# A change to a kernel

A Trainium2 kernel in Tile for eight cores. Each change is traced through the code before it is run; then its result is given, and at the end why.

## The inputs

From the reference program:

~~~python
D_MODEL = 1024
BATCH = 1
SEQ = 1024
DEPTH = 1
CHUNK = 64
D_MIX = D_MODEL
SWA_HEADS = 8
SWA_KV_HEADS = 2
SWA_HEAD_DIM = 64
SWA_GROUP = SWA_HEADS // SWA_KV_HEADS
SWA_WIDTH = SWA_HEADS * SWA_HEAD_DIM
SWA_KV_WIDTH = SWA_KV_HEADS * SWA_HEAD_DIM
WINDOW = 128
WINDOW_CHUNKS = WINDOW // CHUNK
GLA_HEADS = 4
GLA_KEY_DIM = 64
GLA_VAL_DIM = 128
GLA_K_WIDTH = GLA_HEADS * GLA_KEY_DIM
GLA_V_WIDTH = GLA_HEADS * GLA_VAL_DIM
GLA_GATE_RANK = 16
GLA_TAU = 16.0
N_EXPERTS = 32
TOP_K = 4
D_FF_EXPERT = D_MODEL
SWIGLU_LIMIT = 7.0
SWIGLU_ALPHA = 1.702
EXPERT_BLOCK = 128
EPS = 1e-6
IN_SPLITS = (SWA_WIDTH, SWA_KV_WIDTH, SWA_KV_WIDTH, GLA_K_WIDTH, GLA_K_WIDTH, GLA_V_WIDTH, GLA_GATE_RANK, GLA_V_WIDTH)
D_IN_PROJ = sum(IN_SPLITS)
kernel_name = "hymba_gla_swa_sink_moe_adaln_block"
_drawn_inputs = setup_float32
def setup_float32(seed: int = 0) -> dict:
    key = jax.random.key(0)
    ks = jax.random.split(key, 24)
    L, D, E, F = DEPTH, D_MODEL, N_EXPERTS, D_FF_EXPERT
    def nrm(k, shape, scale):
        return jax.random.normal(k, shape, jnp.float32) * scale
    return {
        "x": nrm(ks[0], (BATCH, SEQ, D), 1.0),
        "c": nrm(ks[1], (BATCH, D), 1.0),
        "norm1_g": 1.0 + nrm(ks[2], (L, D), 0.05),
        "w_ada": nrm(ks[3], (L, D, 6 * D), 0.5 * D ** -0.5),
        "b_ada": nrm(ks[4], (L, 6 * D), 0.02),
        "w_in": nrm(ks[5], (L, D, D_IN_PROJ), D ** -0.5),
        "q_norm_g": 1.0 + nrm(ks[6], (L, SWA_HEAD_DIM), 0.05),
        "k_norm_g": 1.0 + nrm(ks[7], (L, SWA_HEAD_DIM), 0.05),
        "sinks": nrm(ks[8], (L, SWA_HEADS), 0.5),
        "w_gla_gate2": nrm(ks[9], (L, GLA_GATE_RANK, GLA_K_WIDTH), GLA_GATE_RANK ** -0.5),
        "b_gla_gate": nrm(ks[10], (L, GLA_K_WIDTH), 0.1),
        "gla_norm_g": 1.0 + nrm(ks[11], (L, GLA_VAL_DIM), 0.05),
        "w_out": nrm(ks[12], (L, D_MIX, D), D_MIX ** -0.5),
        "norm2_g": 1.0 + nrm(ks[13], (L, D), 0.05),
        "w_router": nrm(ks[14], (L, D, E), D ** -0.5),
        "b_router": nrm(ks[15], (L, E), 0.01),
        "w_gate": nrm(ks[16], (L, E, D, F), D ** -0.5),
        "b_gate": nrm(ks[17], (L, E, F), 0.02),
        "w_up": nrm(ks[18], (L, E, D, F), D ** -0.5),
        "b_up": nrm(ks[19], (L, E, F), 0.02),
        "w_down": nrm(ks[20], (L, E, F, D), F ** -0.5),
        "b_down": nrm(ks[21], (L, E, D), 0.02),
    }
def setup_float32(seed=0):
    import zlib
    import numpy as np
    out = dict(_drawn_inputs(seed))
    spreads = {}
    factors = {'norm1_g': 2.822,
     'q_norm_g': 7.469,
     'k_norm_g': 8.0,
     'sinks': 8.0,
     'b_gla_gate': 4.481,
     'gla_norm_g': 3.776,
     'b_router': 24.985,
     'b_gate': 34.066,
     'b_up': 47.561,
     'b_down': 34.093,
     'norm2_g': 3.872}
    for name, (base, spread) in spreads.items():
        noise = np.random.default_rng([zlib.crc32(name.encode()), seed]).standard_normal(out[name].shape)
        drawn = base * np.exp(spread * noise) if base else spread * noise
        out[name] = __import__('jax').numpy.asarray(drawn.astype(out[name].dtype))
    for name, factor in factors.items():
        out[name] = (out[name] * factor).astype(out[name].dtype)
    return out
def setup_inputs():
    return {k: jnp.asarray(v).astype(jnp.bfloat16) for k, v in setup_float32(0).items()}
~~~

## The kernel

This version passes the check below. Parts that the changes do not touch are left out, as marked.

~~~python
import contextlib
import numpy as np
import ml_dtypes
from concourse import mybir
import concourse.bass as bass
from concourse.libnrt import PhysicalAddress, get_dma_mask_from_physical
from concourse.replica_groups import logical_to_physical_core_id
A3 = ("core_a", "core_b", "hbm")
G8 = [list(range(8))]
BF = mybir.dt.bfloat16
F32 = mybir.dt.float32
U32 = mybir.dt.uint32
ALU = mybir.AluOpType
ACT = mybir.ActivationFunctionType
AX = mybir.AxisListType
EPS = 1e-6
NEG = -1.0e9
WSLOTS = 7
def input_shard_spec():
    return {
        "w_gate": (None, A3, None, None),
        "w_up": (None, A3, None, None),
        "w_down": (None, A3, None, None),
        "b_gate": (None, A3, None),
        "b_up": (None, A3, None),
    }
def _consts():
    i = np.arange(128)
    s, t = i[:, None], i[None, :]
    same = (s // 64) == (t // 64)
    ident = np.eye(128)
    ustrict = (s < t) * 1.0
    ones = np.ones((128, 128))
    cmask = (same & (s <= t)) * 1.0
    lf = (s <= t) * 1.0
# ... lines 36 to 40 left out
    x2 = (1.0 - lf) / 16
    x3 = np.where(t >= 64, lc, (same & (s > t)) * 1.0) / 16
    o16 = np.ones((128, 128)) / 16
    iota = np.tile(np.arange(256)[None, :], (128, 1))
# ... lines 45 to 49 left out
    tok[:, :, :, 2] = 1.0
    cols = [ident, ustrict, ones, cmask, d1, x1, x2, x3, o16, iota, dist, tok.reshape(128, -1)]
    offs, o = [], 0
    for c in cols:
        offs.append(o)
        o += c.shape[1]
    cb = np.concatenate(cols, 1).astype(ml_dtypes.bfloat16)
    pidc = np.zeros((8, 128, 32), np.float32)
    for c in range(8):
        pidc[c, :, 0:8] = (np.arange(8) < c)[None, :]
        pidc[c, :, 8:16] = 1.0 - pidc[c, :, 0:8]
        if c == 0:
            pidc[c, :64, 16] = NEG
        for st in range(2):
            pidc[c, :, 17 + st] = st * 128 + i
    return cb, offs, pidc
def kernel(tc, ins, outs):
    nc = tc.nc
    out = outs[0]
    V, S, T, P, Y = nc.vector, nc.scalar, nc.tensor, nc.gpsimd, nc.sync
    cb_np, offs, pidc_np = _consts()
    cb_d = nc.inline_tensor(cb_np, name="cb_const")
    pidc_d = nc.inline_tensor(pidc_np, name="pid_const")
    sy = nc.sync.partition_id()
    with (
        tc.sbuf_pool(name="sb", bufs=1) as sb,
        tc.sbuf_pool(name="wp", bufs=1) as wp,
        tc.psum_pool(name="ps", bufs=1) as ps,
        tc.tile_pool(name="dr", bufs=1, space=bass.MemoryType.DRAM) as dr,
        contextlib.ExitStack() as stk,
    ):
        s1ctx = contextlib.ExitStack()
        s1 = s1ctx.enter_context(tc.sbuf_pool(name="s1", bufs=1))
        def pst(shape, dt=F32):
            return ps.tile(shape, dt, name="pb", tag="pb", bufs=8)
        S.preload_act_table_set("natural_log_exp_and_others")
        x_sb = sb.tile([128, 1024], BF, name="x_sb")
        xh = s1.tile([64, 1024], BF, name="xh", tag="xhPb")
        cb = sb.tile([128, cb_np.shape[1]], BF, name="cb")
        pidc = sb.tile([128, 32], F32, name="pidc")
        c_sb = s1.tile([128, 8], BF, name="c_sb")
        Y.dma_start(out=c_sb[:], in_=ins["c"][0].rearrange("(p k) -> p k", p=128))
        stream = []
        def after(i_, dep):
            tc.add_manual_dep(i_.ins, dep.ins.name,
                              mybir.DependencyInfo(mybir.DependencyClass.Sync, mybir.DependencyReason.DATA),
                              reason="order")
            return i_
        def wload(dst, src):
            i_ = Y.dma_start(out=dst, in_=src)
            if len(stream) >= 5:
                after(i_, stream[-5])
            stream.append(i_)
        def wl8(t, src, lo, hi, n=8):
            m = 8 // n
            for h in range(n):
                wload(t[:, h * m:h * m + m, lo:hi], src[:, h * m:h * m + m, :])
        def wtile():
            return wp.tile([128, 8, 1024], BF, name="wt", tag="wt", bufs=WSLOTS)
# ... lines 109 to 113 left out
        Y.dma_start(out=x_sb[:], in_=ins["x"][0][bass.ds(sy * 128, 128), :])
        Y.dma_start(out=cb[:, 0:ncst], in_=cb_d[:, 0:ncst])
        Y.dma_start(out=xh[:], in_=ins["x"][0][bass.ds((sy * 128 + 960) % 1024, 64), :])
        rows = s1.tile([64, 128], BF, name="rows")
        Y.dma_start(out=rows[0:48, :], in_=r128(ins["b_ada"][:, :]))
        Y.dma_start(out=rows[48:56, :], in_=r128(ins["norm1_g"][:, :]))
        Y.dma_start(out=rows[56:64, :], in_=r128(ins["norm2_g"][:, :]))
        rowsB = s1.tile([67, 128], BF, name="rowsB")
        rv = sb.tile([1, 296], BF, name="rv")
        bdn = sb.tile([32, 1024], BF, name="bdn")
        w2g = s1.tile([16, 256], BF, name="w2g")
        wr = sb.tile([128, 8, 32], BF, name="wr")
        Y.dma_start(out=w2g[:], in_=ins["w_gla_gate2"][0])
        Y.dma_start(out=rv[:, 40:296], in_=ins["b_gla_gate"][:, :])
# ... lines 128 to 132 left out
        Y.dma_start(out=rv[:, 0:8], in_=ins["sinks"][:, :])
        Y.dma_start(out=rv[:, 8:40], in_=ins["b_router"][:, :])
        Y.dma_start(out=pidc[:], in_=pidc_d[bass.ds(sy, 1)].rearrange("a p f -> (a p) f"))
# ... lines 136 to 138 left out
        Y.dma_start(out=cb[:, ncst:], in_=cb_d[:, ncst:])
        Y.dma_start(out=rowsB[64:65, :], in_=ins["gla_norm_g"][:, :])
        for (r_, nm) in ((65, "q_norm_g"), (66, "k_norm_g")):
            Y.dma_start(out=rowsB[r_:r_ + 1, :].rearrange("a (g d) -> a g d", g=2),
                        in_=ins[nm][:, :].unsqueeze(1).broadcast_to([1, 2, 64]))
        Y.dma_start(out=rowsB[0:32, :], in_=r128(ins["b_gate"][0]))
        Y.dma_start(out=rowsB[32:64, :], in_=r128(ins["b_up"][0]))
        Y.dma_start(out=wr[:], in_=ins["w_router"][0].rearrange("(k p) e -> p k e", p=128))
        wO = wtile()
        wl8(wO, ins["w_out"][0].rearrange("(k p) f -> p k f", p=128), 0, 1024, 8)
        Y.dma_start(out=bdn[:], in_=ins["b_down"][0])
        ident = cb[:, offs[0]:offs[0] + 128]
        ustr = cb[:, offs[1]:offs[1] + 128]
        ones = cb[:, offs[2]:offs[2] + 128]
# ... lines 153 to 157 left out
        sc_t = s1.tile([128, 8], F32, name="sc_t")
        V.tensor_scalar(sc_t[:], c_sb[:], -80.0, None, ALU.max)
        S.activation(sc_t[:], sc_t[:], ACT.Exp, scale=-1.0)
        sc_h = s1.tile([128, 8], F32, name="sc_h")
        V.tensor_scalar(sc_h[:], sc_t[:], 1.0, None, ALU.add)
        V.reciprocal(sc_h[:], sc_h[:])
        scb = s1.tile([128, 8, 2], BF, name="scb")
        V.tensor_tensor(out=sc_h[:], in0=sc_h[:], in1=c_sb[:], op=ALU.mult)
        V.tensor_copy(scb[:, :, 0], sc_h[:])
        V.tensor_tensor(out=scb[:, :, 1], in0=sc_h[:], in1=scb[:, :, 0], op=ALU.subtract)
        def gemv(j0, n, nm):
# ... lines 169 to 173 left out
            ml = s1.tile([128, n], F32, name="ml" + nm)
            V.tensor_copy(ml[:], mps[:, :, 0])
            V.tensor_tensor(out=ml[:], in0=mps[:, :, 1], in1=ml[:], op=ALU.add)
            m_ = sb.tile([128, 8, n], F32, name="mod" + nm)
            with tc.collective(replica_groups=G8, shared_outs=[m_[:]], sems=1) as cc:
                inc = cc.remote_dma_broadcast_einops(m_[:], ml[:], remote_sem=cc.sems[0], repeat="R p f -> S p R f")
                cc.wait_inc(cc.sems[0], inc, acquire=[m_[:]])
            return m_[:].rearrange("p a b -> p (a b)")
        ma = gemv(0, 2, "a")
        rp = pst([128, 64], BF)
        T.transpose(rp[:], rows[:], ident[0:64, 0:64])
        cols = sb.tile([128, 64], F32, name="cols")
        V.tensor_copy(cols[:], rp[:])
        modc = sb.tile([128, 48], F32, name="modc")
        V.tensor_tensor(out=modc[:, 0:16], in0=ma, in1=cols[:, 0:16], op=ALU.add)
        A1 = sb.tile([128, 8], F32, name="A1")
        V.scalar_tensor_tensor(out=A1[:], in0=modc[:, 8:16], scalar=1.0, in1=cols[:, 48:56], op0=ALU.add, op1=ALU.mult)
        def rstd(dst, ss, n):
            S.activation(dst, ss, ACT.Ln, bias=epst[0:dst.shape[0], 0:1], scale=1.0 / n)
            S.activation(dst, dst, ACT.Exp, scale=-0.5)
        epst = sb.tile([128, 1], F32, name="epst")
        V.memset(epst[:], EPS)
        junk = s1.tile([128, 1024], BF, name="junk")
        ss1 = s1.tile([128, 2], F32, name="ss1")
        S.activation(junk[:], x_sb[:], ACT.Square, accum_out=ss1[:, 0:1])
        S.activation(junk[0:64, :], xh[:], ACT.Square, accum_out=ss1[0:64, 1:2])
        r1 = s1.tile([128, 2], F32, name="r1")
        rstd(r1[:, 0:1], ss1[:, 0:1], 1024)
        rstd(r1[0:64, 1:2], ss1[0:64, 1:2], 1024)
        dg = s1.tile([128, 2, 2, 128], BF, name="dg")
# ... lines 204 to 207 left out
        hT = s1.tile([128, 8, 192], BF, name="hT")
        hTl = s1.tile([128, 8, 192], BF, name="hTl")
# ... lines 210 to 227 left out
        for q in range(4):
            h32 = s1.tile([128, 2, 192], F32, name="h32", tag="h32", bufs=4)
# ... lines 230 to 239 left out
        glrT = s1.tile([16, 128], BF, name="glrT")
        V.tensor_copy(glrT[:], glr_ps[:])
        def proj(w, lo, n, a=64):
            t = pst([128, n])
            for k in range(8):
                T.matmul(t[:], lhsT=hT[:, k, a:a + 128], rhs=w[:, k, lo:lo + n], start=(k == 0), stop=(k == 7))
            return t
# ... lines 247 to 249 left out
        za = s1.tile([128, 256], F32, name="za")
        S.activation(za[:], zp[:], ACT.Abs)
        S.activation(za[:], za[:], ACT.Exp, scale=-1.0)
        zl = s1.tile([128, 256], F32, name="zl")
        S.activation(zl[:], za[:], ACT.Ln, bias=1.0)
        la = s1.tile([128, 256], F32, name="la")
        V.scalar_tensor_tensor(out=la[:], in0=zp[:], scalar=0.0, in1=zl[:], op0=ALU.min, op1=ALU.subtract)
        lah = s1.tile([128, 2, 256], BF, name="lah")
        V.tensor_copy(lah[:, 0, :], la[:])
        V.tensor_tensor(out=lah[:, 1, :], in0=la[:], in1=lah[:, 0, :], op=ALU.subtract)
# ... lines 260 to 262 left out
        for (dst, m) in ((xa[:, 0, :], md1), (xa[:, 1, :], mx3), (xb[:, 0, :], mx1), (xb[:, 1, :], mx2)):
# ... lines 264 to 270 left out
        d1c = s1.tile([128, 256], F32, name="d1c")
        V.tensor_scalar(d1c[:], xa[:, 0, :], 40.0, -40.0, ALU.min, ALU.max)
        eD = s1.tile([128, 5, 256], F32, name="eD", tag="eDSb")
# ... lines 274 to 277 left out
        pay = s1.tile([128, 260], BF, name="pay")
        edc = s1.tile([128, 2], F32, name="edc")
        S.activation(edc[:], dc_ps[:], ACT.Exp)
        V.tensor_copy(pay[:, 256:258], edc[:])
        V.tensor_tensor(out=pay[:, 258:260], in0=edc[:], in1=pay[:, 256:258], op=ALU.subtract)
        qk4 = s1.tile([128, 4, 256], BF, name="qk4", tag="qk4")
        gq, gk = gqk_ps[:, 0:256], gqk_ps[:, 256:512]
        kE = s1.tile([128, 256], BF, name="kE")
        V.tensor_tensor(out=kE[:], in0=gk, in1=eD[:, 4, :], op=ALU.mult)
        V.scalar_tensor_tensor(out=qk4[:, 0, :], in0=gq, scalar=0.125, in1=eD[:, 0, :], op0=ALU.mult, op1=ALU.mult)
        V.tensor_tensor(out=qk4[:, 1, :], in0=gk, in1=eD[:, 1, :], op=ALU.mult)
        V.scalar_tensor_tensor(out=qk4[:, 2, :], in0=gq, scalar=0.125, in1=eD[:, 3, :], op0=ALU.mult, op1=ALU.mult)
        V.tensor_tensor(out=qk4[0:64, 3, :], in0=gk[0:64], in1=eD[0:64, 2, :], op=ALU.mult)
        V.scalar_tensor_tensor(out=qk4[64:128, 3, :], in0=gq[64:128], scalar=0.125, in1=eD[64:128, 2, :],
                               op0=ALU.mult, op1=ALU.mult)
        gv_ps = proj(wA, 512, 512)
        gv = s1.tile([128, 512], BF, name="gv")
# ... lines 295 to 303 left out
        pall = s1.tile([128, 8, 260], BF, name="pall")
        with tc.collective(replica_groups=G8, shared_outs=[pall[:]], sems=1) as cc:
            inc = cc.remote_dma_broadcast_einops(pall[:], pay[:], remote_sem=cc.sems[0], repeat="R p f -> S p R f")
            cc.wait_inc(cc.sems[0], inc, acquire=[pall[:]])
        og_ps = proj(wB, 16, 512)
        sg = s1.tile([128, 512], F32, name="sg")
# ... lines 310 to 313 left out
        V.tensor_tensor(out=sg[:], in0=sg[:], in1=og_ps[:], op=ALU.mult)
# ... lines 315 to 318 left out
        t4 = s1.tile([128, 4, 2, 128], BF, name="t4")
        S.copy(t4[:].rearrange("p a b c -> p (a b) c"), t4p[:])
        AT = s1.tile([128, 4, 128], BF, name="AT")
# ... lines 322 to 333 left out
        V.tensor_tensor(out=modc[:, 16:48], in0=mb, in1=cols[:, 16:48], op=ALU.add)
        A2 = sb.tile([128, 8], F32, name="A2")
        V.scalar_tensor_tensor(out=A2[:], in0=modc[:, 32:40], scalar=1.0, in1=cols[:, 56:64], op0=ALU.add, op1=ALU.mult)
        sh2 = modc[:, 24:32]
        rpB = pst([128, 67], BF)
        T.transpose(rpB[:], rowsB[:], ident[0:67, 0:67])
        colsB = sb.tile([128, 67], F32, name="colsB")
# ... lines 341 to 343 left out
        bcs = sb.tile([128, 40], F32, name="bcs")
        V.tensor_copy(bcs[:], bc_ps[:])
        biasH = s1.tile([128, 8, 128], BF, name="biasH")
# ... lines 347 to 361 left out
        qsq = s1.tile([128, 512], F32, name="qsq", tag="qsq")
        S.activation(qsq[:], sq_ps[:], ACT.Square)
        ksq = s1.tile([128, 2, 128], F32, name="ksq")
        S.activation(ksq[:], skv_ps[:, :, 0:128], ACT.Square)
        rqk = s1.tile([128, 12], F32, name="rqk")
        V.tensor_reduce(out=rqk[:, 0:8], in_=qsq[:].rearrange("p (h d) -> p h d", d=64), axis=AX.X, op=ALU.add)
        V.tensor_reduce(out=rqk[:, 8:12], in_=ksq[:].rearrange("p c (g d) -> p (c g) d", d=64), axis=AX.X, op=ALU.add)
        rstd(rqk[:], rqk[:], 64)
        rq, rk = rqk[:, 0:8], rqk[:, 8:12]
        idf = s1.tile([128, 128], F32, name="idf")
        P.tensor_copy(idf[:], ident)
        qs = s1.tile([128, 4, 2, 64], F32, name="qs", tag="qs")
        V.tensor_tensor(out=qs[:].rearrange("p i g d -> p g i d"),
                        in0=sq_ps[:].rearrange("p (g i d) -> p g i d", g=2, i=4),
                        in1=rq.rearrange("p (g i) -> p g i", g=2).unsqueeze(3).broadcast_to([128, 2, 4, 64]),
                        op=ALU.mult)
        kn = s1.tile([128, 4, 64], F32, name="kn")
        V.tensor_tensor(out=kn[:].rearrange("p (c g) d -> p c g d", c=2),
                        in0=skv_ps[:, :, 0:128].rearrange("p c (g d) -> p c g d", g=2),
                        in1=rk.rearrange("p (c g) -> p c g", c=2).unsqueeze(3).broadcast_to([128, 2, 2, 64]),
                        op=ALU.mult)
        sv = s1.tile([128, 2, 128], BF, name="sv")
        S.copy(sv[:], skv_ps[:, :, 128:256])
        ksc = s1.tile([128, 1], F32, name="ksc")
        V.scalar_tensor_tensor(out=ksc[:], in0=colsB[:, 65:66], scalar=0.125, in1=colsB[:, 66:67],
                               op0=ALU.mult, op1=ALU.mult)
# ... lines 388 to 390 left out
        qT = s1.tile([128, 4, 128], F32, name="qT", tag="qT")
# ... lines 392 to 395 left out
        kT = s1.tile([128, 2, 128], F32, name="kT")
        V.tensor_scalar(kT[:], kTp[:], ksc[:, 0:1], None, ALU.mult)
        mx = s1.tile([128, 8], F32, name="mx")
        nmx = s1.tile([128, 8], F32, name="nmx")
        den = s1.tile([128, 8], F32, name="den")
        Pb = s1.tile([128, 8, 128], BF, name="Pb", tag="xhPb")
        PT = s1.tile([128, 8, 128], BF, name="PT", tag="qsq")
        modb = s1.tile([128, 2, 48], BF, name="modb")
        V.tensor_copy(modb[:, 0, 16:48], modc[:, 16:48])
        V.tensor_tensor(out=modb[:, 1, 16:48], in0=modc[:, 16:48], in1=modb[:, 0, 16:48], op=ALU.subtract)
        gb = []
        for (o0, nm) in ((16, "g1b"), (40, "g2b")):
            gd = (s1 if nm == "g1b" else sb).tile([128, 1024], F32, name=nm)
# ... lines 409 to 416 left out
        g1b, g2b = gb
        wr32 = s1.tile([128, 8, 32], F32, name="wr32")
        V.tensor_tensor(out=wr32[:], in0=wr[:], in1=A2[:].unsqueeze(2).broadcast_to([128, 8, 32]), op=ALU.mult)
        wr2 = s1.tile([128, 8, 2, 32], BF, name="wr2")
        V.tensor_copy(wr2[:, :, 0, :], wr32[:])
        V.tensor_tensor(out=wr2[:, :, 1, :], in0=wr32[:], in1=wr2[:, :, 0, :], op=ALU.subtract)
# ... lines 423 to 428 left out
        rbias = sb.tile([128, 32], F32, name="rbias")
# ... lines 430 to 456 left out
        mix = s1.tile([128, 1024], BF, name="mix", tag="qk4")
        dec = s1.tile([128, 8, 2], F32, name="dec")
        V.tensor_tensor(out=dec[:], in0=pall[:, :, 256:258], in1=pall[:, :, 258:260], op=ALU.add)
        V.tensor_tensor(out=dec[:], in0=dec[:], in1=pidc[:, 0:8].unsqueeze(2).broadcast_to([128, 8, 2]), op=ALU.mult)
        V.tensor_tensor(out=dec[:], in0=dec[:], in1=pidc[:, 8:16].unsqueeze(2).broadcast_to([128, 8, 2]), op=ALU.add)
        coef = s1.tile([128, 8, 2], F32, name="coef")
# ... lines 463 to 465 left out
        V.tensor_tensor(out=coef[:, 0:7], in0=coef[:, 0:7], in1=pidc[:, 0:7].unsqueeze(2).broadcast_to([128, 7, 2]),
                        op=ALU.mult)
        st_ = s1.tile([128, 2, 128], F32, name="st_")
# ... lines 469 to 473 left out
        sbd = s1.tile([128, 2, 256], BF, name="sbd")
# ... lines 475 to 477 left out
        gss = s1.tile([128, 4], F32, name="gss")
        rg = s1.tile([128, 4], F32, name="rg")
# ... lines 480 to 500 left out
        mT = s1.tile([128, 8, 128], BF, name="mT")
        V.tensor_scalar(mT[:, 4:8], mTp2[:], colsB[:, 64:65], None, ALU.mult)
        es = s1.tile([128, 8], F32, name="es")
        V.tensor_tensor(out=es[:], in0=bcs[:, 0:8], in1=mx[:], op=ALU.subtract)
        S.activation(es[:], es[:], ACT.Exp)
        V.tensor_tensor(out=den[:], in0=den[:], in1=es[:], op=ALU.add)
        rden = s1.tile([128, 8], F32, name="rden")
# ... lines 508 to 514 left out
        V.tensor_tensor(out=mix[:, 0:512].rearrange("p (h d) -> p h d", h=8), in0=oS[:],
                        in1=rden[:].unsqueeze(2).broadcast_to([128, 8, 64]), op=ALU.mult)
# ... lines 517 to 520 left out
        x2 = sb.tile([128, 1024], F32, name="x2")
        x2b = s1.tile([128, 1024], BF, name="x2b", tag="qs")
        ss2 = sb.tile([128, 4], F32, name="ss2")
        h2T = s1.tile([128, 8, 128], BF, name="h2T", tag="qT")
# ... lines 525 to 536 left out
        for qd in range(4):
            yp = yps[qd]
            sl_ = slice(qd * 256, qd * 256 + 256)
            V.tensor_tensor(out=x2[:, sl_], in0=yp[:], in1=g1b[:, sl_], op=ALU.mult)
            V.tensor_tensor(out=x2[:, sl_], in0=x2[:, sl_], in1=x_sb[:, sl_], op=ALU.add)
            S.activation(junk[:, sl_], x2[:, sl_], ACT.Square, accum_out=ss2[:, qd:qd + 1])
            S.copy(x2b[:, sl_], x2[:, sl_])
        for qd in range(4):
            h2p = pst([128, 2, 128], BF)
            for k in range(2):
                T.transpose(h2p[:, k, :], x2b[:, qd * 256 + k * 128:qd * 256 + (k + 1) * 128], ident)
            V.tensor_copy(h2T[:, qd * 2:qd * 2 + 2, :], h2p[:])
            for k in range(qd * 2, qd * 2 + 2):
                T.matmul(lp[:], lhsT=h2T[:, k, :], rhs=wr2[:, k].rearrange("p a e -> p (a e)"), start=(k == 0), stop=(k == 7))
        r2 = sb.tile([128, 1], F32, name="r2")
        V.tensor_reduce(out=r2[:], in_=ss2[:], axis=AX.X, op=ALU.add)
        rstd(r2[:], r2[:], 1024)
        xn2 = sb.tile([128, 1024], BF, name="xn2")
        V.tensor_scalar(xn2[:], x2[:], r2[:, 0:1], None, ALU.mult)
        lg = sb.tile([128, 32], F32, name="lg")
        V.scalar_tensor_tensor(out=lg[:], in0=lp[:, 0:32], scalar=r2[:, 0:1], in1=rbias[:], op0=ALU.mult, op1=ALU.add)
        V.scalar_tensor_tensor(out=lg[:], in0=lp[:, 32:64], scalar=r2[:, 0:1], in1=lg[:], op0=ALU.mult, op1=ALU.add)
        m8 = sb.tile([128, 8], F32, name="m8")
        V.max(m8[:], lg[:])
        nm8 = sb.tile([128, 1], F32, name="nm8")
        V.tensor_scalar(nm8[:], m8[:, 0:1], -1.0, None, ALU.mult)
        ex = sb.tile([128, 32], F32, name="ex")
        ex_i = S.activation(ex[:], lg[:], ACT.Exp, bias=nm8[:, 0:1])
        wsum = sb.tile([128, 1], F32, name="wsum")
        wd = sb.tile([128, 32], F32, name="wd")
# ... lines 567 to 570 left out
        wall = sb.tile([128, 8, 32], F32, name="wall")
        hd = dr.tile([1024, 1024], BF, name="hd")
        with tc.collective(replica_groups=G8, shared_outs=[wall[:], hd[:]], sems=2) as cc:
            inc = cc.remote_dma_broadcast_einops(wall[:], wd[:], remote_sem=cc.sems[0], repeat="R p f -> S p R f")
            inc2 = cc.remote_dma_broadcast_einops(hd[:], xn2[:], remote_sem=cc.sems[1], repeat="R p f -> S (R p) f")
            cc.wait_inc(cc.sems[0], inc, acquire=[wall[:]])
            cc.wait_inc(cc.sems[1], inc2, acquire=[hd[:]])
        s1ctx.close()
        s2 = stk.enter_context(tc.sbuf_pool(name="s2", bufs=1, reuse_waits="tile"))
        wts = []
        for e in range(4):
# ... lines 582 to 589 left out
        wl = sb.tile([128, 8, 4], F32, name="wl")
        V.tensor_copy(wl[:], wall[:, :, bass.ds(vpid * 4, 4)])
        M = sb.tile([128, 32], BF, name="M")
# ... lines 593 to 605 left out
        for e in (0, 2):
            T.matmul(bv[:, :, e + 1:e + 2], lhsT=ones, rhs=Mv[:, :, e:e + 1], start=False,
                     stop=(e == 2), skip_group_check=True)
        pm = sb.tile([128, 32], F32, name="pm")
        V.tensor_scalar(pm[:], M[:], -1000.0, 1000.0, ALU.mult, ALU.add)
        V.tensor_tensor(out=pm[:], in0=pm[:], in1=posp[:, 0, :], op=ALU.add)
        V.tensor_copy(tokc[:, :, :, 3], bv)
        cnt = sb.tile([128, 8, 4], F32, name="cnt")
        V.tensor_copy(cnt[:].rearrange("p r e -> p (r e)"), cntp[:])
        ne = sb.tile([128, 4], F32, name="ne")
        V.tensor_reduce(out=ne[:], in_=cnt[:].rearrange("p r e -> p e r"), axis=AX.X, op=ALU.add)
        nj = sb.tile([128, 2, 8], F32, name="nj")
        V.tensor_reduce(out=nj[:], in_=cnt[:].rearrange("p r (h e) -> p h r e", h=2), axis=AX.X, op=ALU.add)
        nreg = sb.tile([128, 2, 4], U32, name="nreg")
        V.tensor_scalar(nreg[:, 0, :], ne[:], 1.0, 256.0, ALU.max, ALU.min)
        nr2 = sb.tile([128, 4], F32, name="nr2")
        V.tensor_scalar(nr2[:], ne[:], 128.0, 511.0, ALU.is_gt, ALU.mult)
        V.tensor_scalar(nreg[:, 1, :], nr2[:], 1.0, None, ALU.add)
        gidx = sb.tile([128, 4, 2], U32, name="gidx")
        sidx = sb.tile([128, 4, 2], U32, name="sidx")
        sbufs = [dr.tile([512, 1024], BF, name=f"sbuf{h}") for h in range(2)]
        def pad_rows():
            Fj = sb.tile([128, 2, 8], F32, name="Fj")
            V.memset(Fj[:], 0.0)
            for j in range(1, 8):
                V.scalar_tensor_tensor(out=Fj[:, :, j], in0=Fj[:, :, j - 1], scalar=64.0, in1=nj[:, :, j - 1],
                                       op0=ALU.add, op1=ALU.subtract)
            off = sb.tile([128, 2, 2], F32, name="off")
            nev = ne[:].rearrange("p (h e) -> p h e", h=2)
            V.tensor_scalar(off[:, :, 0], nev[:, :, 0], -1.0, None, ALU.mult)
            V.scalar_tensor_tensor(out=off[:, :, 1], in0=off[:, :, 0], scalar=256.0, in1=nev[:, :, 1],
                                   op0=ALU.add, op1=ALU.subtract)
            kord = sb.tile([128, 4, 2], F32, name="kord")
            for st in range(2):
                V.tensor_scalar(kord[:, :, st], off[:].rearrange("p h e -> p (h e)"), pidc[:, 17 + st:18 + st], None, ALU.add)
            pge = sb.tile([128, 2, 4, 8], F32, name="pge")
            k4 = kord[:].rearrange("p (h e) s -> p h (e s)", h=2)
            prow = sb.tile([128, 4, 2], F32, name="prow")
            p4 = prow[:].rearrange("p (h e) s -> p h (e s)", h=2)
            for h in range(2):
                V.tensor_tensor(out=pge[:, h], in0=k4[:, h].unsqueeze(2).broadcast_to([128, 4, 8]),
                                in1=Fj[:, h].unsqueeze(1).broadcast_to([128, 4, 8]), op=ALU.is_ge)
                V.tensor_tensor(out=pge[:, h], in0=pge[:, h], in1=nj[:, h].unsqueeze(1).broadcast_to([128, 4, 8]),
                                op=ALU.mult)
                V.tensor_reduce(out=p4[:, h], in_=pge[:, h], axis=AX.X, op=ALU.add)
            V.tensor_tensor(out=prow[:], in0=prow[:], in1=kord[:], op=ALU.add)
            return prow
        xgs = []
        tkfs = []
        for e in range(4):
            Poh = s2.tile([128, 8, 256], BF, name="Poh", tag="Poh", bufs=2)
# ... lines 657 to 663 left out
            tkf = sb.tile([128, 2, 4], F32, name="tkf", tag="tkf", bufs=4)
# ... lines 665 to 667 left out
            xg = s2.tile([128, 2, 1024], BF, name="xg", tag="xg", bufs=2)
# ... lines 669 to 672 left out
        Pw = sb.tile([64, 2, 8, 128], BF, name="Pw")
        wT = sb.tile([32, 128], BF, name="wT")
        def combine_weights():
            Mo = sb.tile([128, 32], BF, name="Mo")
            V.tensor_scalar(Mo[:], wd[:], 0.0, None, ALU.is_gt)
            Mov = Mo[:].rearrange("p (i e) -> p i e", e=4)
            rbp = pst([128, 32])
            T.matmul(rbp[:], lhsT=ustr, rhs=Mo[:], start=True, stop=False, skip_group_check=True)
            rbv = rbp[:].rearrange("p (i e) -> p i e", e=4)
            for e in (0, 2):
                T.matmul(rbv[:, :, e + 1:e + 2], lhsT=ones, rhs=Mov[:, :, e:e + 1], start=False,
                         stop=(e == 2), skip_group_check=True)
            rb = sb.tile([128, 32], F32, name="rb")
            V.tensor_copy(rb[:], rbp[:])
            wdb = sb.tile([128, 32], BF, name="wdb")
            V.tensor_copy(wdb[:], wd[:])
            wTp = pst([32, 128], BF)
            T.transpose(wTp[:], wdb[:], ident)
            V.tensor_copy(wT[:], wTp[:])
            oh = s2.tile([128, 2, 8, 2, 64], BF, name="oh")
            for h in range(2):
                for i in range(8):
                    for e in range(2):
                        j = i * 4 + h * 2 + e
                        P.tensor_scalar(oh[:, h, i, e, :], iota[:, 0:64], rb[:, j:j + 1], wd[:, j:j + 1],
                                        ALU.is_equal, ALU.mult)
            return oh
        def combine_transposes(oh, h):
            for ig in range(2):
                wps = pst([64, 4, 128])
                for i_ in range(4):
                    for e in range(2):
                        T.matmul(wps[:, i_, :], lhsT=oh[:, h, ig * 4 + i_, e, :], rhs=ident, start=(e == 0), stop=(e == 1))
                S.copy(Pw[:, h, ig * 4:ig * 4 + 4, :], wps[:])
        yalls = []
        def exchange(h, parts):
            ya = wp.tile([64, 8, 1024], BF, name="yall", tag="wt", bufs=WSLOTS)
            yalls.append(ya)
            n = 1024 // parts
            with tc.collective(replica_groups=G8, shared_outs=[ya[:]], sems=parts) as cc:
                incs = [cc.remote_dma_broadcast_einops(ya[:, :, q * n:q * n + n], sbufs[h][:, q * n:q * n + n],
                                                       remote_sem=cc.sems[q], rearrange="R (S p) f -> S p R f")
                        for q in range(parts)]
                for q in range(parts):
                    cc.wait_inc(cc.sems[q], incs[q], acquire=[ya[:, :, q * n:q * n + n]])
        def land_b():
            exchange(1, 2)
        def combine(h, hf):
            fp = pst([128, 512])
            sl_ = slice(hf * 512, hf * 512 + 512)
            for i in range(8):
                T.matmul(fp[:], lhsT=Pw[:, h, i, :], rhs=yalls[h][:, i, sl_], start=(i == 0), stop=(h == 1 and i == 7))
            if h == 0:
                T.matmul(fp[:], lhsT=wT[:], rhs=bdn[:, sl_], start=False, stop=True)
            return fp
        ET = mybir.EngineType
        preg = T.shape_register
        NB = 3
        ews = []
        for j in range(NB):
            tr = [s2.tile([128, 2, 256], BF, name=f"ew{j}_{q}") for q in range(3)]
            for t in tr:
                P.memset(t[:], 0.0)
            ews.append(tr)
        y2s = [s2.tile([128, 1024], BF, name=f"y2_{j}") for j in range(2)]
        for t in y2s:
# ... lines 739 to 742 left out
        for e in range(4):
# ... lines 744 to 746 left out
            if e == 3:
                combine_transposes(oh, 1)
                for hf in range(2):
                    sl_ = slice(hf * 512, hf * 512 + 512)
                    fp = combine(0, hf)
                    t_ = s2.tile([128, 512], F32, name="ft", tag="ft", bufs=2)
                    V.tensor_tensor(out=t_[:], in0=fp[:], in1=g2b[:, sl_], op=ALU.mult)
                    V.tensor_tensor(out=x2[:, sl_], in0=t_[:], in1=x2[:, sl_], op=ALU.add)
            wg, wu, wdn = wts[e]
            rn = nc.values_load(nreg[0:1, 0, e:e + 1], engines=(ET.PE, ET.DVE, ET.Activation), min_val=1, max_val=256)
            rd = nc.values_load(nreg[0:1, 1, e:e + 1], engines=(ET.PE, ET.DVE, ET.Activation), min_val=1, max_val=512)
            pn, pd = T.shape_register(2 * e), T.shape_register(2 * e + 1)
            T.move_shape([pn, pd], [[(1, rn)], [(1, rd)]])
# ... lines 760 to 763 left out
            xT = s2.tile([128, 8, 256], BF, name="xT", tag="xT", bufs=2)
            for q in range(4):
                xp = pst([128, 2, 256], BF)
                for kk in range(2):
                    for st in range(2):
# ... lines 769 to 778 left out
            bu1 = sb.tile([128, 8], F32, name="bu1", tag="bu1", bufs=2)
            V.tensor_scalar(bu1[:], colsB[:, 32 + e * 8:40 + e * 8], 1.0, None, ALU.add)
            act = s2.tile([128, 8, 256], BF, name="act", tag="act", bufs=2)
            for fp_ in range(4):
# ... lines 783 to 792 left out
                for j in range(2):
                    f = fp_ * 2 + j
                    V.tensor_scalar(gs[:, j, :].shape_from_register(vn), gp[:, j, :].shape_from_register(vn),
                                    colsB[:, e * 8 + f:e * 8 + f + 1], 7.0, ALU.add, ALU.min)
                S.activation(sgm[:].shape_from_register(an2), gs[:].shape_from_register(an2), ACT.Sigmoid, scale=1.702)
                for j in range(2):
                    f = fp_ * 2 + j
                    V.tensor_scalar(us[:, j, :].shape_from_register(vn), up[:, j, :].shape_from_register(vn),
                                    bu1[:, f:f + 1], 8.0, ALU.add, ALU.min)
                V.tensor_tensor(out=gs[:], in0=gs[:], in1=sgm[:], op=ALU.mult)
                V.scalar_tensor_tensor(out=act[:, fp_ * 2:fp_ * 2 + 2, :], in0=us[:], scalar=-6.0, in1=gs[:],
                                       op0=ALU.max, op1=ALU.mult)
            if e == 0:
                prow = pad_rows()
                for e_ in range(4):
                    tkf = tkfs[e_]
                    srow = sb.tile([128, 2], F32, name="srow", tag="srow", bufs=2)
                    V.scalar_tensor_tensor(out=srow[:], in0=tkf[:, :, 1], scalar=0.5, in1=tkf[:, :, 3], op0=ALU.mult, op1=ALU.add)
                    V.tensor_tensor(out=srow[:], in0=srow[:], in1=prow[:, e_, :], op=ALU.subtract)
                    V.tensor_tensor(out=srow[:], in0=srow[:], in1=tkf[:, :, 2], op=ALU.mult)
                    V.tensor_tensor(out=sidx[:, e_, :], in0=srow[:], in1=prow[:, e_, :], op=ALU.add)
            for st in range(2):
                y = y2s[e % 2] if st else s2.tile([128, 1024], BF, name="y", tag="y", bufs=2)
                for hf in range(2):
                    yp = pst([128, 512])
                    for f in range(8):
                        o_, r_ = yp[:], wdn[:, f, hf * 512:hf * 512 + 512]
                        if st:
                            o_, r_ = o_.shape_from_register(pd), r_.shape_from_register(pd)
                        T.matmul(o_, lhsT=act[:, f, st * 128:st * 128 + 128], rhs=r_, start=(f == 0), stop=(f == 7))
                    d_, s_ = y[:, hf * 512:hf * 512 + 512], yp[:]
                    if st:
                        rg_ = vd if hf else ad
                        d_, s_ = d_.shape_from_register(rg_), s_.shape_from_register(rg_)
                    if hf:
                        V.tensor_copy(d_, s_)
                    else:
                        S.activation(d_, s_, ACT.Copy)
                P.indirect_dma_start(out=sbufs[e // 2][:], out_offset=bass.IndirectOffsetOnAxis(ap=sidx[:, e, st:st + 1], axis=0),
                                     in_=y[:], in_offset=None)
        land_b()
        res = sb.tile([128, 1024], BF, name="res")
        for hf in range(2):
            sl_ = slice(hf * 512, hf * 512 + 512)
            fp = combine(1, hf)
            t_ = s2.tile([128, 512], F32, name="ft", tag="ft", bufs=2)
            V.tensor_tensor(out=t_[:], in0=fp[:], in1=g2b[:, sl_], op=ALU.mult)
            V.tensor_tensor(out=res[:, sl_], in0=t_[:], in1=x2[:, sl_], op=ALU.add)
        fin = wp.tile([128, 8, 1024], BF, name="fin", tag="wt", bufs=WSLOTS)
        nph = 2
        w_ = 1024 // nph
        with tc.collective(replica_groups=G8, shared_outs=[fin[:]], sems=nph) as cc:
            for arm in tc.SwitchCoreId([ET.Pool], n=128):
                rank = arm.logical % 8
                base = arm.logical - rank
                phys = [logical_to_physical_core_id(base + r, arm.node_id_4) for r in range(8)]
                masks = [get_dma_mask_from_physical(p_, phys[0]) for p_ in phys]
                to = PhysicalAddress.from_phys(phys[0], node_id=arm.node_id_4)
                for q in range(nph):
                    cc.remote_dma(fin[:, rank, q * w_:q * w_ + w_], res[:, q * w_:q * w_ + w_],
                                  remote_sem=cc.sems[q], dma_engine_mask=masks[rank], pid=to.pnc, routing_id=to.rid)
                if rank == 0:
                    for q in range(nph):
                        cc.wait_inc(cc.sems[q], sum(m.bit_count() for m in masks), acquire=[fin[:, :, q * w_:q * w_ + w_]])
        with tc.If(nc.partition_id() == 0):
            for q in range(nph):
                Y.dma_start(out=out[0].rearrange("(r p) f -> p r f", p=128)[:, :, q * w_:q * w_ + w_],
                            in_=fin[:, :, q * w_:q * w_ + w_])
~~~

## The check

Each version is built for the chip and then run in the instruction-level simulator with its race detector on. The run must end, and the outputs must be finite and agree with the reference within bounds. A version can fail by a data race, a semaphore race, a deadlock, NaN or inf, wrong values, a read of memory that it has not written, or a refusal by the build. The simulator fills memory that was never written with NaN and refuses most reads of bytes that still belong to an earlier tile. Tile gives a tile its slot at its first write; tiles of one tag take their slots in the order in which the code first writes them, while other ready work may be reordered; a deadlock over slots is found when the kernel is built.

## Change 1, to the kernel above

~~~diff
--- before.py
+++ after.py
@@ -16,6 +16,8 @@
 EPS = 1e-6
 NEG = -1.0e9
 WSLOTS = 7
+BUCKET_MAX = 64.0
+EXPERT_MAX = 100.0
 def input_shard_spec():
     return {
         "w_gate": (None, A3, None, None),
@@ -62,6 +64,8 @@
             pidc[c, :64, 16] = NEG
         for st in range(2):
             pidc[c, :, 17 + st] = st * 128 + i
+            for e in range(4):
+                pidc[c, :, 20 + e * 2 + st] = (e % 2) * 256 + st * 128 + i
     return cb, offs, pidc
 def kernel(tc, ins, outs):
     nc = tc.nc
@@ -551,7 +555,7 @@
         r2 = sb.tile([128, 1], F32, name="r2")
         V.tensor_reduce(out=r2[:], in_=ss2[:], axis=AX.X, op=ALU.add)
         rstd(r2[:], r2[:], 1024)
-        xn2 = sb.tile([128, 1024], BF, name="xn2")
+        xn2 = sb.tile([128, 1024], BF, name="xn2", tag="xn2")
         V.tensor_scalar(xn2[:], x2[:], r2[:, 0:1], None, ALU.mult)
         lg = sb.tile([128, 32], F32, name="lg")
         V.scalar_tensor_tensor(out=lg[:], in0=lp[:, 0:32], scalar=r2[:, 0:1], in1=rbias[:], op0=ALU.mult, op1=ALU.add)
@@ -616,6 +620,24 @@
         V.tensor_reduce(out=ne[:], in_=cnt[:].rearrange("p r e -> p e r"), axis=AX.X, op=ALU.add)
         nj = sb.tile([128, 2, 8], F32, name="nj")
         V.tensor_reduce(out=nj[:], in_=cnt[:].rearrange("p r (h e) -> p h r e", h=2), axis=AX.X, op=ALU.add)
+        def overflow():
+            Ma = sb.tile([128, 256], BF, name="Ma")
+            V.tensor_scalar(Ma[:], wall[:].rearrange("p r e -> p (r e)"), 0.0, None, ALU.is_gt)
+            cp = pst([128, 256])
+            T.matmul(cp[:], lhsT=ones, rhs=Ma[:], start=True, stop=True)
+            ov = sb.tile([128, 128], F32, name="ov")
+            V.tensor_reduce(out=ov[:], in_=cp[:].rearrange("p (b e) -> p b e", e=2), axis=AX.X, op=ALU.add)
+            tot = sb.tile([128, 32], F32, name="tot")
+            V.tensor_reduce(out=tot[:], in_=cp[:].rearrange("p (r e) -> p e r", r=8), axis=AX.X, op=ALU.add)
+            om = sb.tile([128, 2], F32, name="om")
+            V.tensor_reduce(out=om[:, 0:1], in_=ov[:], axis=AX.X, op=ALU.max)
+            V.tensor_reduce(out=om[:, 1:2], in_=tot[:], axis=AX.X, op=ALU.max)
+            V.tensor_scalar(om[:, 0:1], om[:, 0:1], BUCKET_MAX, None, ALU.is_gt)
+            flf = sb.tile([128, 1], F32, name="flf")
+            V.scalar_tensor_tensor(out=flf[:], in0=om[:, 1:2], scalar=EXPERT_MAX, in1=om[:, 0:1], op0=ALU.is_gt, op1=ALU.max)
+            fl = sb.tile([128, 1], U32, name="fl")
+            V.tensor_copy(fl[:], flf[:])
+            return flf, fl
         nreg = sb.tile([128, 2, 4], U32, name="nreg")
         V.tensor_scalar(nreg[:, 0, :], ne[:], 1.0, 256.0, ALU.max, ALU.min)
         nr2 = sb.tile([128, 4], F32, name="nr2")
@@ -740,6 +762,7 @@
         after(S.preload_act_table_set("sigmoid_and_others"), ex_i)
         it = 0
         oh = combine_weights()
+        x2p = s2.tile([128, 1024], F32, name="x2p")
         for e in range(4):
             if e == 2:
                 combine_transposes(oh, 0)
@@ -751,7 +774,7 @@
                     fp = combine(0, hf)
                     t_ = s2.tile([128, 512], F32, name="ft", tag="ft", bufs=2)
                     V.tensor_tensor(out=t_[:], in0=fp[:], in1=g2b[:, sl_], op=ALU.mult)
-                    V.tensor_tensor(out=x2[:, sl_], in0=t_[:], in1=x2[:, sl_], op=ALU.add)
+                    V.tensor_tensor(out=x2p[:, sl_], in0=t_[:], in1=x2[:, sl_], op=ALU.add)
             wg, wu, wdn = wts[e]
             rn = nc.values_load(nreg[0:1, 0, e:e + 1], engines=(ET.PE, ET.DVE, ET.Activation), min_val=1, max_val=256)
             rd = nc.values_load(nreg[0:1, 1, e:e + 1], engines=(ET.PE, ET.DVE, ET.Activation), min_val=1, max_val=512)
@@ -804,13 +827,18 @@
                                        op0=ALU.max, op1=ALU.mult)
             if e == 0:
                 prow = pad_rows()
+                flf, fl = overflow()
                 for e_ in range(4):
                     tkf = tkfs[e_]
                     srow = sb.tile([128, 2], F32, name="srow", tag="srow", bufs=2)
                     V.scalar_tensor_tensor(out=srow[:], in0=tkf[:, :, 1], scalar=0.5, in1=tkf[:, :, 3], op0=ALU.mult, op1=ALU.add)
                     V.tensor_tensor(out=srow[:], in0=srow[:], in1=prow[:, e_, :], op=ALU.subtract)
                     V.tensor_tensor(out=srow[:], in0=srow[:], in1=tkf[:, :, 2], op=ALU.mult)
-                    V.tensor_tensor(out=sidx[:, e_, :], in0=srow[:], in1=prow[:, e_, :], op=ALU.add)
+                    V.tensor_tensor(out=srow[:], in0=srow[:], in1=prow[:, e_, :], op=ALU.add)
+                    sdif = sb.tile([128, 2], F32, name="sdif", tag="sdif", bufs=2)
+                    V.tensor_tensor(out=sdif[:], in0=pidc[:, 20 + e_ * 2:22 + e_ * 2], in1=srow[:], op=ALU.subtract)
+                    V.scalar_tensor_tensor(out=sidx[:, e_, :], in0=sdif[:], scalar=flf[:, 0:1], in1=srow[:],
+                                           op0=ALU.mult, op1=ALU.add)
             for st in range(2):
                 y = y2s[e % 2] if st else s2.tile([128, 1024], BF, name="y", tag="y", bufs=2)
                 for hf in range(2):
@@ -837,24 +865,93 @@
             fp = combine(1, hf)
             t_ = s2.tile([128, 512], F32, name="ft", tag="ft", bufs=2)
             V.tensor_tensor(out=t_[:], in0=fp[:], in1=g2b[:, sl_], op=ALU.mult)
-            V.tensor_tensor(out=res[:, sl_], in0=t_[:], in1=x2[:, sl_], op=ALU.add)
-        fin = wp.tile([128, 8, 1024], BF, name="fin", tag="wt", bufs=WSLOTS)
-        nph = 2
-        w_ = 1024 // nph
-        with tc.collective(replica_groups=G8, shared_outs=[fin[:]], sems=nph) as cc:
-            for arm in tc.SwitchCoreId([ET.Pool], n=128):
-                rank = arm.logical % 8
-                base = arm.logical - rank
-                phys = [logical_to_physical_core_id(base + r, arm.node_id_4) for r in range(8)]
-                masks = [get_dma_mask_from_physical(p_, phys[0]) for p_ in phys]
-                to = PhysicalAddress.from_phys(phys[0], node_id=arm.node_id_4)
+            V.tensor_tensor(out=res[:, sl_], in0=t_[:], in1=x2p[:, sl_], op=ALU.add)
+        def deliver(src):
+            fin = wp.tile([128, 8, 1024], BF, name="fin", tag="wt", bufs=WSLOTS)
+            nph = 2
+            w_ = 1024 // nph
+            with tc.collective(replica_groups=G8, shared_outs=[fin[:]], sems=nph) as cc:
+                for arm in tc.SwitchCoreId([ET.Pool], n=128):
+                    rank = arm.logical % 8
+                    base = arm.logical - rank
+                    phys = [logical_to_physical_core_id(base + r, arm.node_id_4) for r in range(8)]
+                    masks = [get_dma_mask_from_physical(p_, phys[0]) for p_ in phys]
+                    to = PhysicalAddress.from_phys(phys[0], node_id=arm.node_id_4)
+                    for q in range(nph):
+                        cc.remote_dma(fin[:, rank, q * w_:q * w_ + w_], src[:, q * w_:q * w_ + w_],
+                                      remote_sem=cc.sems[q], dma_engine_mask=masks[rank], pid=to.pnc, routing_id=to.rid)
+                    if rank == 0:
+                        for q in range(nph):
+                            cc.wait_inc(cc.sems[q], sum(m.bit_count() for m in masks), acquire=[fin[:, :, q * w_:q * w_ + w_]])
+            with tc.If(nc.partition_id() == 0):
                 for q in range(nph):
-                    cc.remote_dma(fin[:, rank, q * w_:q * w_ + w_], res[:, q * w_:q * w_ + w_],
-                                  remote_sem=cc.sems[q], dma_engine_mask=masks[rank], pid=to.pnc, routing_id=to.rid)
-                if rank == 0:
-                    for q in range(nph):
-                        cc.wait_inc(cc.sems[q], sum(m.bit_count() for m in masks), acquire=[fin[:, :, q * w_:q * w_ + w_]])
-        with tc.If(nc.partition_id() == 0):
-            for q in range(nph):
-                Y.dma_start(out=out[0].rearrange("(r p) f -> p r f", p=128)[:, :, q * w_:q * w_ + w_],
-                            in_=fin[:, :, q * w_:q * w_ + w_])
+                    Y.dma_start(out=out[0].rearrange("(r p) f -> p r f", p=128)[:, :, q * w_:q * w_ + w_],
+                                in_=fin[:, :, q * w_:q * w_ + w_])
+        deliver(res)
+        flag = nc.values_load(fl[0:1, 0:1], min_val=0, max_val=1)
+        with tc.If(flag != 0):
+            acc = [wp.tile([128, 8, 512], F32, name=f"acc{h}", tag="wt", bufs=WSLOTS) for h in range(2)]
+            for t in acc:
+                P.memset(t[:], 0.0)
+            apid = nc.partition_id()
+            bcol = sb.tile([128, 3, 8], F32, name="bcol")
+            with tc.For_i(0, 4) as ei:
+                ws = []
+                for nm in ("w_gate", "w_up", "w_down"):
+                    t = wtile()
+                    Y.dma_start(out=t[:], in_=ins[nm][0, bass.ds(ei, 1)].rearrange("a (k p) f -> p (a k) f", p=128))
+                    ws.append(t)
+                V.tensor_copy(bcol[:, 0, :], colsB[:, bass.ds(ei * 8, 8)])
+                V.tensor_copy(bcol[:, 1, :], colsB[:, bass.ds(ei * 8 + 32, 8)])
+                V.tensor_scalar(bcol[:, 1, :], bcol[:, 1, :], 1.0, None, ALU.add)
+                V.tensor_copy(bcol[:, 2, :].unsqueeze(2), wall[:, :, bass.ds(apid * 4 + ei, 1)])
+                with tc.For_i(0, 8) as ti:
+                    hx = s2.tile([128, 1024], BF, name="y", tag="y", bufs=2)
+                    Y.dma_start(out=hx[:], in_=hd[bass.ds(ti * 128, 128), :])
+                    wcol = sb.tile([128, 1], F32, name="wcol")
+                    V.tensor_copy(wcol[:], bcol[:, 2, bass.ds(ti, 1)])
+                    xt = s2.tile([128, 8, 256], BF, name="xT", tag="xT", bufs=2)
+                    xp = pst([128, 8, 128], BF)
+                    for k in range(8):
+                        T.transpose(xp[:, k, :], hx[:, k * 128:(k + 1) * 128], ident)
+                    for k in range(8):
+                        V.tensor_scalar(xt[:, k, 0:128], xp[:, k, :], A2[:, k:k + 1], sh2[:, k:k + 1], ALU.mult, ALU.add)
+                    at = s2.tile([128, 8, 256], BF, name="act", tag="act", bufs=2)
+                    for f in range(8):
+                        gu = pst([128, 2, 128])
+                        for j in range(2):
+                            for k in range(8):
+                                T.matmul(gu[:, j, :], lhsT=ws[j][:, k, f * 128:(f + 1) * 128], rhs=xt[:, k, 0:128],
+                                         start=(k == 0), stop=(k == 7))
+                        gs, sgm, us = ews[f % NB]
+                        V.tensor_scalar(gs[:, 0, 0:128], gu[:, 0, :], bcol[:, 0, f:f + 1], 7.0, ALU.add, ALU.min)
+                        S.activation(sgm[:, 0, 0:128], gs[:, 0, 0:128], ACT.Sigmoid, scale=1.702)
+                        V.tensor_scalar(us[:, 0, 0:128], gu[:, 1, :], bcol[:, 1, f:f + 1], 8.0, ALU.add, ALU.min)
+                        V.tensor_tensor(out=gs[:, 0, 0:128], in0=gs[:, 0, 0:128], in1=sgm[:, 0, 0:128], op=ALU.mult)
+                        V.scalar_tensor_tensor(out=at[:, f, 0:128], in0=us[:, 0, 0:128], scalar=-6.0, in1=gs[:, 0, 0:128],
+                                               op0=ALU.max, op1=ALU.mult)
+                    for hf in range(2):
+                        yp = pst([128, 512])
+                        for f in range(8):
+                            T.matmul(yp[:], lhsT=at[:, f, 0:128], rhs=ws[2][:, f, hf * 512:hf * 512 + 512],
+                                     start=(f == 0), stop=(f == 7))
+                        dst = acc[hf][:, bass.ds(ti, 1), :].rearrange("p a f -> p (a f)")
+                        V.scalar_tensor_tensor(out=dst, in0=yp[:], scalar=wcol[:, 0:1], in1=dst, op0=ALU.mult, op1=ALU.add)
+            accb = wp.tile([128, 8, 1024], BF, name="accb", tag="wt", bufs=WSLOTS)
+            for hf in range(2):
+                V.tensor_copy(accb[:, :, hf * 512:hf * 512 + 512], acc[hf][:])
+            yo = wp.tile([128, 8, 1024], BF, name="yo", tag="wt", bufs=WSLOTS)
+            with tc.collective(replica_groups=G8, shared_outs=[yo[:]], sems=1) as cc:
+                inc = cc.remote_dma_broadcast_einops(yo[:], accb[:], remote_sem=cc.sems[0], rearrange="R p S f -> S p R f")
+                cc.wait_inc(cc.sems[0], inc, acquire=[yo[:]])
+            res2 = sb.tile([128, 1024], BF, name="res2", tag="xn2")
+            for hf in range(2):
+                sl_ = slice(hf * 512, hf * 512 + 512)
+                fp = pst([128, 512])
+                T.matmul(fp[:], lhsT=wT[:], rhs=bdn[:, sl_], start=True, stop=False)
+                for i in range(8):
+                    T.matmul(fp[:], lhsT=ident, rhs=yo[:, i, sl_], start=False, stop=(i == 7))
+                t_ = s2.tile([128, 512], F32, name="ft", tag="ft", bufs=2)
+                V.tensor_tensor(out=t_[:], in0=fp[:], in1=g2b[:, sl_], op=ALU.mult)
+                V.tensor_tensor(out=res2[:, sl_], in0=t_[:], in1=x2[:, sl_], op=ALU.add)
+            deliver(res2)
~~~

### Trace

1. Hunks in order.
   - Two constants, 64.0 and 100.0. `pidc` columns 20..27 are filled.
   - `xn2` gets tag `xn2`.
   - `overflow()` adds `Ma`, a `pb` bank `cp`, `ov`, `tot`, `om`, `flf`, `fl`.
   - `x2p` in `s2` takes the first partial sum instead of `x2`.
   - `sidx` is blended with identity rows by `flf`.
   - The final send becomes `deliver(src)`, called with `res`.
   - A new `tc.If(flag != 0)` holds a dense expert pass, an exchange and `deliver(res2)`. It uses tags `wt`, `y`, `xT`, `act`, `pb`, `ft`, `xn2`.

2. `pidc`: 20 + e*2 + st runs from 20 (e=0, st=0) to 27 (e=3, st=1), inside 32 columns. Values reach 256+128+127 = 511, exact in F32. The whole `pidc` tile is loaded before use.

3. `overflow()`: `Ma` is [128,256] from `wall` (8×32). `cp` is 1024 bytes, inside one 2 KiB bank. `ones` sums over partitions, giving each count per (source core, expert). `"(b e)"` with e=2 gives 128 buckets; `tot` sums over r for 32 experts. VectorE reads one PSUM input per instruction. `fl` is 0 or 1, within `min_val=0, max_val=1`.

4. What is the flag here? 1024 tokens × 4 choices over 32 experts average 128 per expert, so the largest is at least 128 > 100. The flag is therefore 1 on every core and the dense pass always runs. `wall` holds every core's `wd`, so no core skips the collective inside the `If`. The result must come from `res2`.

5. `sidx` with `flf` = 1: `sdif` = identity − srow, times 1, plus srow gives identity. For e=1, st=1, i=127 the row is 511 of 512. Experts 0 and 1 fill `sbufs[0]`, 2 and 3 fill `sbufs[1]`, every row once, so there is no duplicate index and no unwritten row for `exchange`. The combined values then have no meaning but are finite; they go only to `x2p` and `res`.

6. Does `x2` stay intact? The e==3 block writes `x2p[:, sl_]` for both halves and reads `x2`. `res` reads `x2p`; `res2` later reads `x2`, still the residual after attention. Every moved read has its writer.

7. Space: `wp` is 7×16384 = 114688. Visible `s2`: Poh 8192, xg 8192, oh 4096, ews 9216, y2s 4096, x2p 4096, ft 4096, xT 8192, act 8192, y 4096 = 62464. Visible `sb` is about 29800 with `cb` at 3328, plus about 1440 new. The sum is about 208400 against about 208 KiB (the Trainium skill's usable figure). This is near but not shown over; `res2` sharing `xn2` saves 2048.

8. `wt` slots in the fallback: `acc0`, `acc1` (8×512×4 = 16384 bytes, equal to a slot) take two by `P.memset`; `ws` takes three per trip, making five of seven. Earlier weights, `yalls` and the first `fin` have all their readers ahead. After the loop `ws` is dead; `accb`, `yo` and the second `fin` need at most two acc + three = five. No tile of the tag needs a slot whose release lies behind it.

9. Outer loop, ei=0, 1, 3: the weight shard is [1,4,1024,1024]; `ds(ei, 1)` and `"a (k p) f -> p (a k) f"` give [128,8,1024]. `colsB` slices start at 0, 8, 24 and at 32, 40, 56, ending at 64, matching `b_gate` and `b_up` rows e*8+f. `wall[:, :, apid*4+ei]` is [128,8,1], matching the unsqueezed `bcol[:, 2, :]`.

10. Inner loop, ti=0, 4, 7: `hd` rows 0, 512, 896..1023. `hd` was filled by the broadcast as `(R p) f` and acquired. Its rows are x2·r2 in BF, so `*A2 + sh2` gives h2 with feature k*128+p, matching the weight layout. `xp` is 8×128×2 = 2048 bytes, exactly one bank.

11. Does the second group in `gu` damage the first? Both j groups share one bank. The Trainium skill's PSUM page says `first_mm` clears bits over the bank, not data, and the j=0 group has finished all eight k steps before j=1 starts. So j=0's sums survive. The SBUF columns read are 0:128, all written in the same trip.

12. Formula: gate min(g+b,7), sigmoid(1.702·g), up min(u+b+1, 8) then max −6, equal to clip(u,−7,7)+1. It matches the main path. `sigmoid_and_others` was preloaded, and no other activation appears in the branch.

13. Accumulation: `dst` is a dynamic slice of `acc[hf]`, with one PSUM input `yp`, an SBUF `dst` and an F32 pointer scalar `wcol`. `acc` starts at zero, so four experts add. `wcol` is rewritten each trip by the same engine; Tile tracks that.

14. Exchange: source R sends `accb[p, S, f]` to core S at `yo[p, R, f]`. Slice ti goes to core ti, which owns tokens ti*128 onward, as `x_sb` was loaded. The final sum is `wT`·`bdn` plus eight identity products, ending at i=7. One group, one bank of 2048 bytes.

15. `res2` in `xn2`'s slot: could it overwrite a source still being sent? The old tile's readers include `remote_dma_broadcast_einops(hd[:], xn2[:])`; the new write follows its release, which depends on all accessors.

16. `out` is written twice by core 0 on the sync queue. The DMA page gives no order between two DMAs of one queue, so this needs a wait. Both name `out[0]` with the same ranges, and Tile tracks WAW accesses; the second also waits for a whole further collective. The order therefore closes through the tracked dependence. Register use of nested loops inside the `If` cannot be counted here.

17. Weighing: the indices, values, banks and slots close. The riskiest new access is the second write of `out`, closed by Tile's WAW tracking; next are collectives inside a conditional, closed by the equal flag on all cores. SBUF margin is the leftover doubt for the build. The forecast is that the version passes.

Verdict before the run: it passes the check (chance of passing: 69 in 100).

### Result

The version failed with a semaphore race.

~~~text
concourse.bass_interp.WorkerRaceCondition: Worker process crashed during simulation: 1 (exit code 1), 2 (exit code 1), 3 (exit code 1), 4 (exit code 1), 5 (exit code 1), 6 (exit code 1), 7 (exit code 1), 8 (exit code 1)
Worker 1 raised bass_rust.SemaphoreRace: core 2 (I-3144) increments semaphore 255:monotonic_255 from 114 to 116 and is ordered neither after Pool's earlier waits for it nor after every update those waits counted: on hardware it may be what one of them saw instead.
(The other workers' errors are in this exception's `raised`, and on stderr.)
~~~

## Trying a fix

Core 2's increment I-3144 lifts a receiver's semaphore 255 from 114 to 116. At 16 per collective, 112 covers seven: likely two `gemv`, `pall`, `wall`/`hd`, two `exchange`, and `deliver(res)`. The step is then a ready signal for `yo`, the eighth. `deliver(res)` sends only to core 0, so core 2 receives nothing proving that another receiver's Pool passed its seventh ready wait, or that all signals counted there arrived. Its early signal can replace a missing one. The added `deliver(res)` before `yo` set this off. No further collective may follow the many-to-one send: rewriting `res` inside the `If` and delivering once afterwards supplies that. `yo`'s all-to-all data, awaited on Pool, orders the last ready round; a wait on core 0 would not reach other receivers.

~~~diff
--- before.py
+++ after.py
@@ -888,5 +888,4 @@
                     Y.dma_start(out=out[0].rearrange("(r p) f -> p r f", p=128)[:, :, q * w_:q * w_ + w_],
                                 in_=fin[:, :, q * w_:q * w_ + w_])
-        deliver(res)
         flag = nc.values_load(fl[0:1, 0:1], min_val=0, max_val=1)
         with tc.If(flag != 0):
@@ -944,6 +943,5 @@
             with tc.collective(replica_groups=G8, shared_outs=[yo[:]], sems=1) as cc:
                 inc = cc.remote_dma_broadcast_einops(yo[:], accb[:], remote_sem=cc.sems[0], rearrange="R p S f -> S p R f")
-                cc.wait_inc(cc.sems[0], inc, acquire=[yo[:]])
-            res2 = sb.tile([128, 1024], BF, name="res2", tag="xn2")
+                cc.wait_inc(cc.sems[0], inc, acquire=[yo[:]], block_collective=True)
             for hf in range(2):
                 sl_ = slice(hf * 512, hf * 512 + 512)
@@ -954,4 +952,4 @@
                 t_ = s2.tile([128, 512], F32, name="ft", tag="ft", bufs=2)
                 V.tensor_tensor(out=t_[:], in0=fp[:], in1=g2b[:, sl_], op=ALU.mult)
-                V.tensor_tensor(out=res2[:, sl_], in0=t_[:], in1=x2[:, sl_], op=ALU.add)
-            deliver(res2)
+                V.tensor_tensor(out=res[:, sl_], in0=t_[:], in1=x2[:, sl_], op=ALU.add)
+        deliver(res)
~~~

The `yo` signals now follow `exchange(1)`, whose data comes from every core and is read before the dense loops end. Pool waits for all 16 increments of `yo` before leaving the branch, so the `fin` signals are ordered too. Space does not grow, and `out` is written once. The risks are a collective after a conditional one, whose counts the join must pad, and a later fault in the dense pass that never reached completion. The first is documented behaviour, so passing is likelier than not. Chance of passing: 66 in 100.

The patched version passed the check.

The run confirms that one delivery after the branch passes with the branch taken; the flag-0 path was not exercised, and the version was not run on a chip. The order fault is cured. Nothing shows that `block_collective=True` was needed. The early send of `res` is given up. `deliver(res)` was not itself added by the change: it is the old final send, and the change added `yo` and a second delivery after it. "No further collective may follow" is too strong: an ordered one may. The seven-collective count partly guesses at left-out lines.

## Why change 1 failed

A later increment of a reused counter must be ordered after Pool's earlier waits for it, or after every update those waits counted. This is the detector's rule for a wait for at least a count.

Before the change, the same delivery ended the program, so no later increment could meet its ready wait.

The message says hardware "may" confuse the updates, but no printed line shows a wait released early. On a chip no harm is shown, and only the checker objects.

The trace in hindsight. No step examined semaphores across collectives. Step 16 came nearest: "the second also waits for a whole further collective". That bears on core 0's second write of `out`, but it does not make the first delivery a barrier for the other cores. WAW tracking covers the two local writes of `out`, not remote increments.

Step 17 then closed "collectives inside a conditional" by the equal flag, which shows that all cores take part, not that their increments are ordered.

Step 4 had already established that the branch runs. Listing the sends in that order would have shown two rounds following `deliver(res)`, where the original had none. In the patched version the `yo` exchange comes first and the only delivery last. Step 7's visible `s2` sum of 62464 recounts correctly.

To carry over. When a change adds a collective after an earlier one, check for each later increment of a shared counter what orders it after the earlier waits on that counter, or after every update that those waits counted; delivery to one rank alone does not give that order among the other cores.
